# A change to a kernel

A Trainium2 kernel in Tile. Each change is traced through the code before it is run; then its result is given, and at the end why.

## The inputs

From the reference program:

~~~python
D_MODEL = 1024
BATCH = 1
SEQ = 512
DEPTH = 2
D_FF = 2816
NORM_EPS = 1e-6
FFN_RES_WEIGHT = 0.5
D_CONV = D_MODEL
CONV_WIDTH = 31
CONV_LN_EPS = 1e-5
MLA_HEADS = 8
Q_LORA = 512
KV_LORA = 256
QK_NOPE = 128
QK_ROPE = 64
V_HEAD = 128
ROPE_THETA = 10000.0
Q_BLOCK = 128
IN_COLS = 2 * D_CONV + Q_LORA + KV_LORA + QK_ROPE
OUT_COLS = D_CONV + MLA_HEADS * V_HEAD
RWKV_HEAD = 64
RWKV_HEADS = D_MODEL // RWKV_HEAD
DECAY_LORA = 64
AAA_LORA = 64
GATE_LORA = 128
RWKV_GN_EPS = 64e-5
N_SHIFT_MIX = 6
kernel_name = 'hybrid_conv_mla_rwkv7_macaron'
~~~

The reference program's inputs, by name, type and shape:

~~~text
x: float32 [1, 512, 1024]
positions: int32 [1, 512]
ffn_norm: float32 [2, 2, 1024]
ffn_w_gate: float32 [2, 2, 1024, 2816]
ffn_w_up: float32 [2, 2, 1024, 2816]
ffn_w_down: float32 [2, 2, 2816, 1024]
mix_norm_even: float32 [1, 1024]
w_in: float32 [1, 1024, 2880]
conv_w: float32 [1, 31, 1024]
conv_b: float32 [1, 1024]
conv_ln_g: float32 [1, 1024]
conv_ln_b: float32 [1, 1024]
q_norm: float32 [1, 512]
w_uq: float32 [1, 512, 1536]
kv_norm: float32 [1, 256]
w_ukv: float32 [1, 256, 2048]
w_out: float32 [1, 2048, 1024]
mix_norm_odd: float32 [1, 1024]
time_mu: float32 [1, 6, 1024]
w_r: float32 [1, 1024, 1024]
w_k: float32 [1, 1024, 1024]
w_v: float32 [1, 1024, 1024]
w_o: float32 [1, 1024, 1024]
w0: float32 [1, 1024]
w1: float32 [1, 1024, 64]
w2: float32 [1, 64, 1024]
a0: float32 [1, 1024]
a1: float32 [1, 1024, 64]
a2: float32 [1, 64, 1024]
g1: float32 [1, 1024, 128]
g2: float32 [1, 128, 1024]
k_k: float32 [1, 1024]
k_a: float32 [1, 1024]
r_k: float32 [1, 16, 64]
ln_x_g: float32 [1, 1024]
ln_x_b: float32 [1, 1024]
final_norm: float32 [1024]
~~~

## The kernel

This version passes the check below. Parts that the changes do not touch are left out, as marked.

~~~python
from contextlib import ExitStack, contextmanager
from itertools import zip_longest
import numpy as np
import concourse.bass as bass
import concourse.tile as tile
from concourse import mybir
from concourse.masks import make_identity
F32 = mybir.dt.float32
F32R = mybir.dt.float32r
I32 = mybir.dt.int32
AF = mybir.ActivationFunctionType
ALU = mybir.AluOpType
AX = mybir.AxisListType
P = 128
T = 512
D = 1024
KD = D // P
DFF = 2816
NJ = DFF // P
NORM_EPS = 1e-6
C = 64
NC = T // C
RAW, UNIT = 8, 4
CONV_STEPS = 0, 1, 1, 2, 3, 4, 5, 6
FIRST = 2
MIX_GROUPS = 1, 1, 1, 1, 1, 3
RWKV_GROUPS = 4, 4
PROJ_GROUPS = {"w_k": (2, 2, 2, 2), "w_r": (2, 2, 2, 2), "w_v": (2, 2, 2, 2)}
DECAY = float(np.exp(-0.5))
ROWS = slice(0, 64), slice(64, P)
class Weights:
    def __init__(self, k, src, nblocks, name):
        self.k, self.src, self.n, self.name = k, src, nblocks, name
        self.q = self.loaded = 0
        self.raws, self.raw, self.hi, self.lo = [], None, None, None
    def load(self):
        k, q = self.k, self.loaded
        u, c, m = q // 16, q % 16, min(RAW, self.n - q)
        raw = k.wpool.tile([P, RAW * P], F32, tag="raw", name=f"{self.name}r{q}", bufs=k.nraw)
        k.nc.sync.dma_start(out=raw[:, : m * P], in_=self.src[u, :, c * P : (c + m) * P])
        self.raws.append(raw)
        self.loaded += m
    def next(self, n=1):
        k, nc, q = self.k, self.k.nc, self.q
        if q % RAW == 0:
            if self.loaded == q:
                self.load()
            self.raw = self.raws.pop(0)
        if q % UNIT == 0:
            m = min(UNIT, self.n - q)
            part = self.raw[:, (q % RAW) * P : (q % RAW + m) * P]
            self.hi = k.wpool.tile([P, UNIT * P], F32R, tag="whi", name=f"{self.name}h{q}", bufs=k.nsplit)
            self.lo = k.wpool.tile([P, UNIT * P], F32R, tag="wlo", name=f"{self.name}l{q}", bufs=k.nsplit)
            nc.scalar.copy(out=self.hi[:, : m * P], in_=part)
            nc.vector.tensor_sub(self.lo[:, : m * P], part, self.hi[:, : m * P].bitcast(F32))
        self.q += n
        s = slice((q % UNIT) * P, (q % UNIT + n) * P)
        return self.hi[:, s], self.lo[:, s]
class Trunk:
    def __init__(self, tc, ctx, vecs):
        self.tc, self.nc = tc, tc.nc
        nc = self.nc
        self.cpool = ctx.enter_context(tc.tile_pool(name="consts", bufs=1))
        self.dram = ctx.enter_context(tc.tile_pool(name="scratch", bufs=1, space=bass.MemoryType.DRAM))
        self.vecs, self.vec = vecs, {}
        self.load_vectors(self.cpool, "norms")
        self.ident = self.cpool.tile([P, P], F32, name="ident")
        make_identity(nc, self.ident)
        self.ones = self.cpool.tile([P, P], F32, name="ones")
        nc.gpsimd.memset(self.ones, 1.0)
        self.mhalf = self.cpool.tile([P, 8], F32, name="mhalf")
        nc.scalar.activation(out=self.mhalf, in_=self.ones[:, 0:8], func=AF.Copy, scale=-0.5)
        self.rest_mu = self.cpool.tile([P, 6 * KD], F32, name="rest_mu")
        nc.vector.tensor_scalar(out=self.rest_mu, in0=self.col("time_mu", 0, 6 * KD), scalar1=-1.0, scalar2=1.0, op0=ALU.mult, op1=ALU.add)
        self.x = [self.cpool.tile([P, T], F32, name=f"x{f}") for f in range(KD)]
        self.n = 0
        self.nraw, self.nsplit = 3, 4
        self.wpool = ctx.enter_context(tc.tile_pool(name="weights", bufs=1))
        self.xpool = ctx.enter_context(tc.tile_pool(name="operands", bufs=1))
    @contextmanager
    def phase(self, name, bufs, banks):
        self.bufs = bufs
        with self.tc.tile_pool(name=name, bufs=1, reuse_waits="tile") as self.apool:
            with self.psum_banks(name, banks):
                yield
    @contextmanager
    def psum_banks(self, name, banks):
        self.banks = banks
        with self.tc.tile_pool(name=name + "_ps", bufs=1, space=bass.MemoryType.PSUM, reuse_waits="tile") as self.ps:
            yield
    def tile(self, name, tag="t", dt=F32, n=T):
        self.n += 1
        if tag == "xs":
            return self.xpool.tile([P, n], dt, tag=tag, name=f"{name}_{self.n}", bufs=16)
        return self.apool.tile([P, n], dt, tag=tag, name=f"{name}_{self.n}", bufs=self.bufs[tag])
    def small(self, name, n=4, dt=F32):
        self.n += 1
        return self.apool.tile([P, n], dt, tag=f"s{n}", name=f"{name}_{self.n}", bufs=self.bufs.get(f"s{n}", 8))
    def psum(self, name, tag="ps"):
        self.n += 1
        return self.ps.tile([P, T], F32, tag=tag, name=f"{name}_{self.n}", bufs=self.banks[tag])
    def col(self, name, k=0, n=1):
        part, c, _ = COLS[name]
        return self.vec[part][:, c + k : c + k + n]
    def load_vectors(self, pool, part):
        cols = PARTS[part]
        t = pool.tile([P, cols.stop - cols.start], F32, tag="vec", name="vec_" + part, bufs=1)
        self.nc.sync.dma_start(out=t, in_=self.vecs[:, cols])
        self.vec[part] = t
    def product(self, out, w, x, start, stop):
        nc = self.nc
        (wh, wl), (xh, xl) = w, x
        nc.tensor.matmul(out, lhsT=wh, rhs=xh, start=start, stop=False)
        nc.tensor.matmul(out, lhsT=wh, rhs=xl, start=False, stop=False)
        nc.tensor.matmul(out, lhsT=wl, rhs=xh, start=False, stop=stop)
    def split(self, src, name, tag):
        hi, lo = self.tile(name + "h", tag, F32R), self.tile(name + "l", tag, F32R)
        self.nc.scalar.copy(out=hi, in_=src)
        self.nc.vector.tensor_sub(lo, src, hi.bitcast(F32))
        return hi, lo
    def sum_squares(self, tiles, tag="t"):
        nc = self.nc
        sqs = []
        for x in tiles:
            sq = self.tile("sq", tag)
            nc.scalar.activation(out=sq, in_=x, func=AF.Square)
            if len(sqs) == 2:
                nc.vector.tensor_add(sqs[0], sqs[0], sqs.pop())
            sqs.append(sq)
        return sqs
    def token_mean(self, addends, count, tag="pt", eps=0.0):
        nc = self.nc
        ps = self.psum("tf", tag)
        for i, a in enumerate(addends):
            for b in range(4):
                nc.tensor.matmul(ps[:, b : b + 1], lhsT=a[:, b * P : (b + 1) * P], rhs=self.ones[:, 0:1],
                                 start=i + b == 0, stop=(i == len(addends) - 1), skip_group_check=True)
        m = self.small("tm")
        nc.vector.tensor_scalar(out=m, in0=ps[:, 0:4], scalar1=1.0 / count, scalar2=eps, op0=ALU.mult, op1=ALU.add)
        return m
    def inv_root(self, m, r=None):
        r = self.small("ir") if r is None else r
        self.nc.gpsimd.tensor_tensor(out=r, in0=m, in1=self.mhalf[:, 0:4], op=ALU.pow)
        return r
    def spread_psum(self, r, tag="t", bank="pt"):
        nc = self.nc
        dg = self.tile("dg", tag)
        for b in range(4):
            nc.vector.tensor_scalar_mul(dg[:, b * P : (b + 1) * P], self.ident, r[:, b : b + 1])
        ps = self.psum("bc", bank)
        nc.tensor.matmul(ps, lhsT=self.ones, rhs=dg, start=True, stop=True)
        return ps
    def await_norm(self, gain, last=False):
        self.n += 1
        self.gain, self.last, self.xs = gain, last, []
        self.squares = [self.cpool.tile([P, T], F32, tag="r", name=f"r{self.n}", bufs=2)]
    def finished(self, f):
        nc = self.nc
        g = self.col(self.gain, f)
        sq = self.tile("sq") if f else self.squares[0]
        if self.last:
            self.xs.append(self.tile("xg", "xs"))
        else:
            self.xs.append((self.tile("xh", "xs", F32R), self.tile("xl", "xs", F32R)))
            hi, lo = self.xs[-1]
            nc.scalar.activation(out=hi, in_=self.x[f], func=AF.Copy, scale=g)
            nc.vector.scalar_tensor_tensor(out=lo, in0=self.x[f], scalar=g, in1=hi.bitcast(F32), op0=ALU.mult, op1=ALU.subtract)
        nc.scalar.activation(out=sq, in_=self.x[f], func=AF.Square)
        if self.last:
            nc.scalar.activation(out=self.xs[f], in_=self.x[f], func=AF.Copy, scale=g)
        if self.last and f == KD - 1:
            self.squares.append(sq)
        elif f:
            nc.vector.tensor_add(self.squares[0], self.squares[0], sq)
    def norm_column(self):
        rcol = self.cpool.tile([P, 4], F32, tag="rcol", name=f"rcol{self.n}", bufs=2)
        return self.inv_root(self.token_mean(self.squares, D, eps=NORM_EPS), rcol)
    def norm(self):
        rcol = self.norm_column()
        self.nc.vector.tensor_copy(self.squares[0], self.spread_psum(rcol))
        return self.squares[0], rcol
    def ffn(self, name, w_gu, w_down, coming, x=None, out=None):
        with self.phase(name, {"h": 2 * NJ, "t": 10}, {"ps": 6, "pt": 2}):
            gu = Weights(self, w_gu, 2 * NJ * KD, name + "gu")
            if x is not None:
                for f in range(KD):
                    self.nc.sync.dma_start(out=self.x[f], in_=x[:, f, :])
                    if f in (0, 2, 4):
                        gu.load()
                    self.finished(f)
            self.ffn_body(name, gu, w_down, coming, out)
    def dense_group(self, n, w, xs, tag="ps"):
        out = [self.psum("grp", tag) for _ in range(n)]
        for k, x in enumerate(xs):
            for ps in out:
                self.product(ps, w.next(), x, k == 0, k == len(xs) - 1)
        return out
    def ffn_body(self, name, gu, w_down, coming, out):
        nc = self.nc
        xs = self.xs
        dn = Weights(self, w_down, NJ * KD, name + "dn")
        first = self.dense_group(2 * FIRST, gu, xs)
        r, _ = self.norm()
        hs = []
        for j in range(NJ):
            if j < FIRST:
                ps = first[2 * j : 2 * j + 2]
            else:
                ps = [self.psum("g"), self.psum("u")]
                for p in ps:
                    self.dense(p, gu, xs)
            t = self.tile("t")
            nc.vector.tensor_mul(t, ps[0], r)
            s = self.tile("s")
            nc.scalar.activation(out=s, in_=t, func=AF.Silu)
            h = self.tile("h")
            nc.vector.tensor_mul(h, s, ps[1])
            hs.append(self.split(h, "h", "h"))
        self.await_norm(*coming)
        for f in range(KD):
            p = self.psum("d")
            self.dense(p, dn, hs)
            t = self.tile("t")
            nc.vector.scalar_tensor_tensor(out=t, in0=p, scalar=0.5, in1=r, op0=ALU.mult, op1=ALU.mult)
            nc.vector.tensor_add(self.x[f], self.x[f], t)
            self.finished(f)
            if self.last and f == 5:
                half = self.turned(0)
        if self.last:
            self.final(out, half)
    def rope_tables(self, pos):
        nc = self.nc
        pi = self.tile("pos", dt=I32)
        nc.sync.dma_start(out=pi, in_=pos.partition_broadcast(P))
        a, n, c = self.tile("ang"), self.tile("turn"), self.tile("red")
        self.cos, self.sin = self.tile("cos", "a"), self.tile("sin", "a")
        nc.vector.tensor_copy(a, pi)
        nc.vector.tensor_scalar_mul(a, a, self.col("inv_freq"))
        magic = 1.5 * 2.0**23
        nc.vector.tensor_scalar(out=n, in0=a, scalar1=1 / (2 * np.pi), scalar2=magic, op0=ALU.mult, op1=ALU.add)
        nc.vector.tensor_scalar_add(n, n, -magic)
        c1 = 6.28125
        c2 = float(np.float32(np.floor((2 * np.pi - c1) * 2**20) / 2**20))
        for part in (c1, c2, 2 * np.pi - c1 - c2):
            nc.vector.scalar_tensor_tensor(out=a, in0=n, scalar=-part, in1=a, op0=ALU.mult, op1=ALU.add)
        nc.vector.tensor_scalar(out=a, in0=a, scalar1=3.1415925, scalar2=-3.1415925, op0=ALU.min, op1=ALU.max)
        nc.vector.scalar_tensor_tensor(out=c, in0=a, scalar=-1.0, in1=a, op0=ALU.mult, op1=ALU.max)
        nc.scalar.activation(out=self.sin, in_=a, func=AF.Sin, scale=self.col("sign"))
        nc.scalar.activation(out=self.cos, in_=c, func=AF.Sin, scale=-1.0, bias=self.col("half_pi"))
    def rope(self, src, out):
        nc = self.nc
        sw, t = self.tile("sw"), self.tile("rt")
        nc.scalar.copy(out=sw[0:64, :], in_=src[64:128, :])
        nc.scalar.copy(out=sw[64:128, :], in_=src[0:64, :])
        nc.vector.tensor_mul(t, src, self.cos)
        nc.vector.tensor_mul(sw, sw, self.sin)
        nc.vector.tensor_add(out, t, sw)
    def latent(self, zs, gain, r, rcol):
        nc = self.nc
        m = self.token_mean(self.sum_squares(zs, "ln"), len(zs) * P, "pt")
        v, f = self.small("lv"), self.small("lf")
        nc.vector.tensor_mul(v, m, rcol)
        nc.vector.tensor_mul(v, v, rcol)
        nc.vector.tensor_scalar_add(v, v, NORM_EPS)
        nc.vector.tensor_mul(f, self.inv_root(v), rcol)
        rho = self.tile("rho", "ln")
        nc.vector.tensor_copy(rho, self.spread_psum(f, "ln", "pt"))
        out = []
        for k, z in enumerate(zs):
            nc.vector.scalar_tensor_tensor(out=z, in0=z, scalar=self.col(gain, k), in1=rho, op0=ALU.mult, op1=ALU.mult)
            out.append(self.split(z, "lat", "a"))
        return out
    def dense(self, out, w, xs):
        for i, x in enumerate(xs):
            self.product(out, w.next(), x, i == 0, i == len(xs) - 1)
    def mixer(self, pos, *args):
        with self.phase("mixer", {"a": 33, "cv": KD + 1, "hp": 2, "p": 8, "t": 5, "ln": 3, "s1": 12}, {"ps": 3, "sc": 2, "pt": 2, "wo": 1}):
            self.load_vectors(self.apool, "mixer")
            self.rope_tables(pos)
            self.hd = self.dram.tile([KD, P, 2, T // 2 + 3], F32, name="hd")
            self.causal_mask()
            self.mixer_body(*args)
    def causal_mask(self):
        nc = self.nc
        self.mask = self.apool.tile([P, T], F32, tag="mask", name="mask", bufs=1)
        nc.gpsimd.memset(self.mask, 0.0)
        nc.gpsimd.affine_select(out=self.mask[:, T - P :], in_=self.mask[:, T - P :], pattern=[[-1, P]],
                                compare_op=ALU.is_ge, fill=-1e30, base=0, channel_multiplier=1)
    def shifted(self, c, pa, t):
        h = self.tile("hp", "hp", n=T + 6).rearrange("p (f u) -> p f u", f=2)
        self.nc.gpsimd.memset(h[:, :, 0:3], 0.0)
        pa, t = (x.rearrange("p (u f) -> p f u", f=2) for x in (pa, t))
        self.nc.vector.scalar_tensor_tensor(out=h[:, :, 3:], in0=pa, scalar=0.5, in1=t, op0=ALU.mult, op1=ALU.mult)
        self.nc.sync.dma_start(out=self.hd[c], in_=h)
    def conv_taps(self, c):
        nc = self.nc
        n, row = T // 2, T // 2 + 3
        ps, e = self.psum("cv", "pt"), self.tile("ce", "p")
        out = self.tile("cv", "cv")
        for half in range(2):
            part = slice(n * half, n * half + n)
            d = self.tile("cd", "a")
            shape = [P, 16, 16, 2]
            nc.vector.tensor_mul(d.rearrange("p (m i f) -> p m i f", i=16, f=2),
                                 self.col("conv_t", 64 * c + 32 * half, 32).rearrange("p (m f) -> p m f", f=2).unsqueeze(2).to_broadcast(shape),
                                 self.col("diag", 0, 16).unsqueeze(1).unsqueeze(3).to_broadcast(shape))
            xs = []
            for i in range(4):
                if i % 2 == 0:
                    x = self.tile("cx", "a")
                xs.append(x[:, n * (i % 2) : n * (i % 2) + n])
                src = self.hd[c, 64 * half + 16 * i : 64 * half + 16 * i + 16]
                nc.sync.dma_start(out=xs[i], in_=bass.AP(src.tensor, src.offset, [[row, 32], [1, 4], [1, n]]))
            for m in range(4):
                for i in range(4):
                    nc.tensor.matmul(ps[32 * i : 32 * i + 32, n * half + 4 * m : n * half + n], lhsT=d[:, 128 * i + 32 * m : 128 * i + 32 * m + 32],
                                     rhs=xs[i][:, : n - 4 * m], start=m == 0, stop=m == 3, skip_group_check=True)
            nc.scalar.activation(out=e[:, part], in_=ps[:, part], func=AF.Identity, bias=self.col("conv_b", 2 * c + half))
            nc.sync.dma_start(out=out[ROWS[half]], in_=e[:, part])
        return out
    def mixer_body(self, w_in, w_uq, w_uk, w_uv, w_out_attn, w_out_conv, coming):
        nc = self.nc
        scale = (128 + 64) ** -0.5
        xs = self.xs
        w = Weights(self, w_in, 23 * KD, "win")
        z = []
        first = self.dense_group(3, w, xs)
        r, rcol = self.norm()
        for i in range(6):
            if i < 3:
                ps = first[i]
            else:
                ps = self.psum("lat")
                self.dense(ps, w, xs)
            z.append(self.tile("z", "p"))
            nc.scalar.copy(out=z[i], in_=ps)
        ps = self.psum("kpe")
        self.dense(ps, w, xs)
        kr = self.tile("kr")
        nc.vector.tensor_mul(kr, ps, r)
        self.rope(kr, kr)
        kpe = []
        for par in range(2):
            kpe.append(self.tile("kpe", "a"))
            nc.vector.tensor_scalar_mul(kpe[par], kr, self.col("parity", par))
        cs = []
        for c in range(KD):
            if c == 0:
                xq = self.latent(z[:4], "q_norm", r, rcol)
                xkv = self.latent(z[4:], "kv_norm", r, rcol)
            pa, pg = self.psum("ca"), self.psum("cg", "sc")
            self.dense(pa, w, xs)
            self.dense(pg, w, xs)
            t = self.tile("gl")
            nc.vector.tensor_mul(t, pg, r)
            nc.scalar.activation(out=t, in_=t, func=AF.Tanh, scale=0.5)
            nc.vector.scalar_tensor_tensor(out=t, in0=t, scalar=1.0, in1=r, op0=ALU.add, op1=ALU.mult)
            self.shifted(c, pa, t)
            if c:
                cs.append(self.conv_taps(c - 1))
        cs.append(self.conv_taps(KD - 1))
        conv = self.conv_out(cs, w_out_conv)
        next(conv)
        wv = Weights(self, w_uv, 16, "wuv")
        v = [[None] * 2 for _ in range(4)]
        for g in range(2):
            wb = [wv.next(4) for _ in range(2)]
            for b in range(4):
                ps = self.psum("v")
                for k in range(2):
                    xh, xl = (a[:, b * P : (b + 1) * P] for a in xkv[k])
                    wh, wl = wb[k]
                    nc.tensor.matmul(ps, lhsT=xh, rhs=wh, start=(k == 0), stop=False)
                    nc.tensor.matmul(ps, lhsT=xh, rhs=wl, start=False, stop=False)
                    nc.tensor.matmul(ps, lhsT=xl, rhs=wh, start=False, stop=(k == 1))
                v[b][g] = self.tile("v", "a")
                nc.scalar.copy(out=v[b][g], in_=ps)
        wq, wk = Weights(self, w_uq, 12 * 4, "wuq"), Weights(self, w_uk, 16, "wuk")
        def scores(h):
            nonlocal qpe
            if h % 2 == 0:
                ps = self.psum("qpe")
                self.dense(ps, wq, xq)
                qpe = self.tile("qpe", "p")
                self.rope(ps, qpe)
            psq, psk = self.psum("qn"), self.psum("kn")
            self.dense(psq, wq, xq)
            self.dense(psk, wk, xkv)
            qn, kn = self.tile("qn", "p"), self.tile("kn", "p")
            nc.scalar.copy(out=qn, in_=psq)
            nc.scalar.copy(out=kn, in_=psk)
            out = []
            for i in range(4):
                n, q = (i + 1) * P, slice(i * P, (i + 1) * P)
                ps = self.psum("sc", "sc")
                nc.tensor.matmul(ps[:, :n], lhsT=qn[:, q], rhs=kn[:, :n], start=True, stop=False)
                nc.tensor.matmul(ps[:, :n], lhsT=qpe[:, q], rhs=kpe[h % 2][:, :n], start=False, stop=True)
                p = self.tile("p", "p")
                low, den = self.small("low", 1), self.small("den", 1)
                nc.vector.tensor_tensor_reduce(out=p[:, :n], in0=ps[:, :n], in1=self.mask[:, T - n :], scale=-scale,
                                               scalar=3e38, op0=ALU.add, op1=ALU.min, accum_out=low)
                nc.scalar.activation(out=p[:, :n], in_=p[:, :n], func=AF.Exp, scale=-1.0, bias=low, accum_out=den)
                nc.vector.reciprocal(den, den)
                nc.scalar.activation(out=p[:, :n], in_=p[:, :n], func=AF.Copy, scale=den)
                out.append(p)
            return out
        def values(h, probs):
            po = self.psum("o")
            for i, p in enumerate(probs):
                n, q = (i + 1) * P, slice(i * P, (i + 1) * P)
                pt = self.psum("pt", "pt")
                for b in range(i + 1):
                    nc.tensor.transpose(pt[:, b * P : (b + 1) * P], p[:, b * P : (b + 1) * P], self.ident)
                pT = self.tile("pT")
                nc.scalar.copy(out=pT[:, :n], in_=pt[:, :n])
                for b in range(i + 1):
                    nc.tensor.matmul(po[:, q], lhsT=v[b][h // 4][:, (h % 4) * P : (h % 4 + 1) * P],
                                     rhs=pT[:, b * P : (b + 1) * P], start=(b == 0), stop=(b == i))
            return self.split(po, "o", "xs")
        qpe, os = None, []
        probs = scores(0)
        for h in range(8):
            after = scores(h + 1) if h < 7 else None
            os.append(values(h, probs))
            probs = after
            for _ in range(CONV_STEPS.count(h)):
                next(conv)
        for _ in conv:
            pass
        wo = Weights(self, w_out_attn, KD * KD, "woa")
        self.await_norm(*coming)
        self.close(wo, os, MIX_GROUPS, "ps")
    def close(self, w, xs, groups, tag, old=None):
        f = 0
        for n in groups:
            for ps in self.dense_group(n, w, xs, tag):
                self.nc.vector.tensor_add(self.x[f], (old or self.x)[f], ps)
                self.finished(f)
                f += 1
    def conv_out(self, cs, w_out):
        nc = self.nc
        total = self.tile("cs", "ln")
        nc.vector.tensor_add(total, cs[0], cs[1])
        for a in cs[2:7]:
            nc.vector.tensor_add(total, total, a)
        mu = self.spread_psum(self.token_mean([total, cs[7]], D, "wo"), "ln", "wo")
        for a in cs:
            nc.vector.tensor_sub(a, a, mu)
        rs = self.spread_psum(self.inv_root(self.token_mean(self.sum_squares(cs, "ln"), D, "wo", 1e-5)), "ln", "wo")
        ys = []
        for c, a in enumerate(cs):
            nc.vector.scalar_tensor_tensor(out=a, in0=a, scalar=self.col("conv_ln_g", c), in1=rs, op0=ALU.mult, op1=ALU.mult)
            y, hi, lo = self.tile("cy"), self.tile("cyh", "cv", F32R), self.tile("cyl", "a", F32R)
            nc.scalar.activation(out=y.rearrange("p (u f) -> p f u", f=2), in_=a.rearrange("p (f u) -> p f u", f=2), func=AF.Silu,
                                 bias=self.col("conv_ln_b", c))
            nc.scalar.copy(out=hi, in_=y)
            nc.vector.tensor_sub(lo, y, hi.bitcast(F32))
            ys.append((hi, lo))
        yield
        wo = Weights(self, w_out, KD * KD, "woc")
        for f in range(KD):
            ps = self.psum("wo", "wo")
            self.dense(ps, wo, ys)
            nc.vector.tensor_add(self.x[f], self.x[f], ps)
            yield
    def time_mix(self, src, coming):
        bufs = {"t": 13, "s": 6, "mx": 2, "q": 4, "so0": 2, "so1": 2, "m": 3}
        with self.phase("rwkv", bufs, {"ps": 2, "xy": 4, "pt": 2}):
            self.load_vectors(self.apool, "rwkv")
            self.recur(*self.time_mix_inputs(src), coming)
    def keep(self, name, dt=F32, n=T):
        return self.apool.tile([P, n], dt, tag=name, name=name, bufs=1)
    def time_mix_inputs(self, src):
        nc = self.nc
        def derived(name, src, mul, add):
            out = self.keep(name, n=src.shape[1])
            nc.vector.tensor_scalar(out=out, in0=src, scalar1=mul, scalar2=add, op0=ALU.mult, op1=ALU.add)
            return out
        self.half_w0 = derived("half_w0", self.col("w0", 0, KD), 0.5, 0.0)
        self.half_a0 = derived("half_a0", self.col("a0", 0, KD), 0.5, 0.0)
        self.half_ka = derived("half_ka", self.col("k_a", 0, KD), 0.5, 0.0)
        self.rest_ka = derived("rest_ka", self.col("k_a", 0, KD), -0.5, 1.0)
        self.neg_kk = derived("neg_kk", self.col("k_k", 0, KD), -1.0, 0.0)
        self.resets = self.apool.tile([P, T], F32, tag="resets", name="resets", bufs=1)
        nc.gpsimd.memset(self.resets, 1.0)
        nc.gpsimd.memset(self.resets[:, ::C], 0.0)
        self.zero = self.keep("zero", n=2)
        nc.gpsimd.memset(self.zero, 0.0)
        self.pc = self.keep("pc", n=KD * NC).rearrange("p (f c) -> p f c", f=KD)
        self.kbd = self.dram.tile([NC, 2, P, 4, 2, C], F32, name="kbd")
        self.ard = self.dram.tile([NC // 2, 4, P, 2, 2, 2 * C], F32, name="ard")
        self.ebd, self.ud = (self.dram.tile([NC // 2, 2, P, 4, 2 * C], F32, name=n) for n in ("ebd", "ud"))
        self.ld = [self.dram.tile([C, 2, 4, NC, C], F32, name=f"ld{g}") for g in range(2)]
        self.td = [self.dram.tile([P, 32, 32], F32, name=f"td{g}") for g in range(2)]
        self.tnd = [self.dram.tile([64, 32, 32], F32, name=f"tnd{g}") for g in range(2)]
        spill = self.dram.tile([KD, P, T], F32, name="spill")
        for k in range(KD):
            self.nc.sync.dma_start(out=spill[k], in_=self.x[k])
        hid, hg = self.lora_hidden(src["w_lora1"])
        xn = self.x
        w = {n: Weights(self, src[n], m, n) for n, m in
             (("w_r", 64), ("w_k", 64), ("w_v", 64), ("w_o", 64), ("w_g2", 8))}
        high = self.tc.high_priority
        self.yall = self.keep("ys", n=KD * T).rearrange("p (f t) -> p f t", f=KD)
        self.ys = [self.yall[:, f] for f in range(KD)]
        uv = self.keep("uv", n=KD * 2 * T).rearrange("p (f t) -> p f t", f=KD)
        self.pb, self.uv = uv, uv.rearrange("p f (c j v) -> p f c j v", c=NC, j=2)
        k, r, v = (self.project(xn, m, w[n], PROJ_GROUPS[n]) for m, n in ((2, "w_k"), (0, "w_r"), (3, "w_v")))
        raw, *wa = (self.tile("wa", "q", dt, n=KD * P) for dt in (F32, F32R, F32R))
        self.nc.sync.dma_start(out=raw, in_=src["w_wa"])
        nc.scalar.copy(out=wa[0], in_=raw)
        nc.vector.tensor_sub(wa[1], raw, wa[0].bitcast(F32))
        vectors = []
        for f in range(KD):
            nc.scalar.copy(out=self.ys[f], in_=next(k))
            with high():
                vectors.append(self.decays(f, [t[:, f * P : (f + 1) * P] for t in wa], hid))
                if f:
                    self.chunk_vectors(f - 1, *vectors[f - 1])
        with high():
            self.chunk_vectors(7, *vectors[7])
        for f in range(KD):
            ps = next(r)
            with high():
                self.readout(f, self.receptance(f, ps, self.tile("ro", "s")))
            if f in (0, 4):
                self.solve(f // 4)
        for f in range(KD):
            ps = next(v)
            with high():
                self.values(f, ps)
                if f in (3, 5):
                    self.merge(f // 5)
        return hg, w, spill
    def gates(self, hg, w):
        nc = self.nc
        self.gate = []
        for f in range(KD):
            ps = self.psum("g2", "xy")
            self.product(ps, w.next(), hg, True, True)
            if f % 2 == 0:
                self.gate.append(self.tile("gate", "q", n=2 * T).rearrange("p (f t) -> p f t", f=2))
            nc.scalar.activation(out=self.gate[f // 2][:, f % 2], in_=ps, func=AF.Copy, scale=self.col("ln_x_g", f))
            nc.vector.scalar_tensor_tensor(out=self.ys[f], in0=self.ys[f], scalar=self.col("ln_x_b", f), in1=ps, op0=ALU.add, op1=ALU.mult)
    def time_mix_output(self, w, spill, coming):
        nc = self.nc
        old = []
        for k in range(KD):
            old.append(self.tile("xo"))
            self.nc.sync.dma_start(out=old[k], in_=spill[k])
        gated = []
        for f in range(KD):
            gated.append(self.split(self.ys[f], "yo", "xs"))
        self.await_norm(*coming)
        self.close(w, gated, RWKV_GROUPS, "xy", old)
    def project(self, xn, m, w, groups):
        xs = []
        for n in groups:
            out = [self.psum("pr", "xy") for _ in range(n)]
            for k in range(KD):
                if len(xs) <= k:
                    xs.append(self.mix_tile(xn, m, k))
                for ps in out:
                    self.product(ps, w.next(), xs[k], k == 0, k == KD - 1)
            yield from out
    def mix_tile(self, xn, i, k):
        c = KD * i + k
        nc = self.nc
        hi, lo = (self.tile(n, "xs", F32R) for n in ("xmh", "xml"))
        t = self.tile("mx", "mx")
        nc.scalar.activation(out=t, in_=xn[k], func=AF.Copy, scale=self.rest_mu[:, c : c + 1])
        nc.vector.scalar_tensor_tensor(out=t[:, 1:], in0=xn[k][:, : T - 1], scalar=self.col("time_mu", c), in1=t[:, 1:],
                                       op0=ALU.mult, op1=ALU.add)
        nc.scalar.copy(out=hi, in_=t)
        nc.vector.tensor_sub(lo, t, hi.bitcast(F32))
        return hi, lo
    def decays(self, f, w, hid):
        nc = self.nc
        pw, pa = self.psum("w", "xy"), self.psum("a", "xy")
        for n, (wp, hp) in enumerate(((0, 0), (0, 1), (1, 0))):
            for ps, q in zip((pw, pa), ROWS):
                nc.tensor.matmul(ps, lhsT=w[wp][q], rhs=hid[hp][q], start=n == 0, stop=n == 2)
        k = self.ys[f]
        s, a, gate, nkk = (self.tile(n) for n in ("s", "a", "gate", "nkk"))
        nc.scalar.activation(out=s, in_=pw, func=AF.Tanh, scale=0.5, bias=self.half_w0[:, f : f + 1])
        nc.scalar.activation(out=a, in_=pa, func=AF.Tanh, scale=0.5, bias=self.half_a0[:, f : f + 1])
        nc.vector.tensor_scalar(out=s, in0=s, scalar1=0.5, scalar2=0.5, op0=ALU.mult, op1=ALU.add)
        nc.vector.tensor_tensor_scan(out=s, data0=self.resets, data1=s, initial=0.0, op0=ALU.mult, op1=ALU.add)
        nc.scalar.activation(out=nkk, in_=k, func=AF.Copy, scale=self.neg_kk[:, f : f + 1])
        nc.scalar.activation(out=gate, in_=a, func=AF.Identity, scale=self.half_ka[:, f : f + 1], bias=self.rest_ka[:, f : f + 1])
        nc.vector.tensor_mul(k, k, gate)
        nc.scalar.activation(out=gate, in_=nkk, func=AF.Square)
        n = self.small("nk", 8)
        nc.vector.tensor_scalar_max(n, self.head_sums(gate), 1e-24)
        nc.gpsimd.tensor_tensor(out=n, in0=n, in1=self.mhalf, op=ALU.pow)
        return s, a, gate, nkk, n
    def chunk_vectors(self, f, c, a, e, nkk, n):
        nc = self.nc
        g, i = f // 4, f % 4
        pd, be = self.pb[:, f, :T], self.pb[:, f, T:]
        nc.scalar.activation(out=pd, in_=c, func=AF.Exp, scale=-DECAY)
        nc.scalar.activation(out=c, in_=c, func=AF.Exp, scale=DECAY)
        nc.gpsimd.tensor_copy(self.pc[:, f, :], pd[:, C - 1 :: C])
        nc.scalar.copy(out=e.rearrange("p (h v) -> p h v", v=64), in_=n.unsqueeze(2).to_broadcast([P, 8, 64]))
        inv = self.psum("sp", "pt")
        for b in range(4):
            nc.tensor.transpose(inv[:, b * P : (b + 1) * P], e[:, b * P : (b + 1) * P], self.ident)
        nc.vector.tensor_mul(nkk, nkk, inv)
        nc.vector.scalar_tensor_tensor(out=a, in0=a, scalar=1.0, in1=nkk, op0=ALU.add, op1=ALU.mult)
        nc.vector.scalar_tensor_tensor(out=be, in0=a, scalar=-0.5, in1=c, op0=ALU.mult, op1=ALU.mult)
        al, pv = (t.rearrange("p (c t) -> p c t", c=NC) for t in (nkk, pd))
        nc.vector.tensor_mul(al[:, :, 1:], al[:, :, 1:], pv[:, :, : C - 1])
        nc.vector.tensor_mul(c, c, self.ys[f])
        self.by_chunk(self.ard[:, f // 2, :, f % 2, 0], nkk)
        for j in range(2):
            r = ROWS[j]
            self.by_chunk(self.kbd[:, g, r, i, j], c[r])
            self.by_chunk(self.kbd[:, g, r, i, 1 - j], be[r])
# ... lines 619 to 621 left out
    def receptance(self, f, pr, ro):
        nc = self.nc
        nc.vector.scalar_tensor_tensor(out=self.ys[f], in0=pr, scalar=self.col("r_k", f), in1=self.ys[f], op0=ALU.mult, op1=ALU.mult)
        nc.vector.tensor_mul(ro, pr, self.pb[:, f, :T])
        return ro
    def readout(self, f, ro):
        nc = self.nc
        self.by_chunk(self.ard[:, f // 2, :, f % 2, 1], ro)
        eb = self.tile("eb", "s")
        nc.vector.tensor_mul(eb.rearrange("p (c t) -> p c t", c=NC), self.chunk_products(self.pb[:, f, T:], ro).rearrange("p (c t) -> p c t", c=NC),
                             self.col("mask", C, C).unsqueeze(1).to_broadcast([P, NC, C]))
        self.by_chunk(self.ebd[:, f // 4, :, f % 4], eb)
    def by_chunk(self, out, t):
        self.nc.sync.dma_start(out=out.rearrange("c p t -> p c t"), in_=t.rearrange("p (c t) -> p c t", c=out.shape[0]))
    def chunk_products(self, a, b):
        ps = self.psum("ab")
        for c in range(NC):
            t = slice(c * C, c * C + C)
            for j in range(2):
                self.nc.tensor.matmul(ps[ROWS[1 - j], t], lhsT=a[ROWS[j], t], rhs=b[ROWS[j], t], start=True, stop=True)
        return ps
    def solve(self, g):
        nc = self.nc
        lt = self.tile("ls", "q", n=1024).rearrange("p (s t) -> p s t", s=32)
        tt = self.tile("ts", "q", n=1024).rearrange("p (s t) -> p s t", s=32)
# ... lines 647 to 651 left out
        for j in range(31):
            shape = [P, j + 1, 31 - j]
            o = self.tile("so", f"so{g}", n=256)[:, : (j + 1) * (31 - j)].rearrange("p (s t) -> p s t", s=j + 1)
# ... lines 655 to 657 left out
        for h in range(4):
            t = slice(8 * h, 8 * h + 8)
            tn = self.tile("tn", f"so{g}", n=256).rearrange("p (t s) -> p t s", s=32)
            nc.scalar.copy(out=tn[0:64], in_=tt[0:64, :, t].rearrange("p s t -> p t s"))
            self.nc.sync.dma_start(out=self.tnd[g][:, t], in_=tn[0:64])
    def merge(self, g):
        nc = self.nc
        us = [self.tile("u", "q", n=2 * T).rearrange("p (x t) -> p x t", t=C) for _ in range(2)]
# ... lines 666 to 671 left out
        lq, tq, uq, zq = (self.tile(n).rearrange("p (x t) -> p x t", t=32) for n in ("lq", "tq", "uq", "zq"))
# ... lines 673 to 677 left out
        ps = self.psum("z")
# ... lines 679 to 683 left out
        for n in range(4):
            q, j = slice(32 * n, 32 * n + 32), n // 2
            rows = slice(64 - 64 * j, 96 - 64 * j)
            ps = self.psum("u", "pt")
            for x in range(16):
                nc.tensor.matmul(ps[rows, 32 * x : 32 * x + 32], lhsT=zq[q, x], rhs=uq[q, x], start=True, stop=True)
# ... lines 690 to 692 left out
    def values(self, f, pv):
# ... lines 694 to 697 left out
        vf = self.tile("vf")
        nc.scalar.copy(out=vf, in_=pv)
        ps = self.psum("vt")
# ... lines 701 to 705 left out
        for j in range(2):
            h = slice(64 * j, 64 * j + 64)
            nc.scalar.copy(out=uv[h, :, j], in_=ps[h].rearrange("p (c v) -> p c v", c=NC))
        ps = self.psum("bo", "pt")
        nc.tensor.matmul(ps, lhsT=self.col("same", 0, P), rhs=self.ys[f], start=True, stop=True)
        y = self.ys[f]
        nc.vector.tensor_mul(y, vf, ps)
    def head_sums(self, x):
        ps = self.psum("hs")
        for b in range(4):
            self.nc.tensor.matmul(ps[:, 2 * b : 2 * b + 2], lhsT=x[:, b * P : (b + 1) * P], rhs=self.col("same", 0, P)[:, ::64],
                                  start=True, stop=True)
        return ps[:, 0:8]
    def lora_hidden(self, w_lora):
        nc = self.nc
        raw = [self.wpool.tile([P, RAW * P], F32, tag="raw", name=f"wl1_{h}", bufs=self.nraw) for h in range(2)]
# ... lines 722 to 724 left out
        for k in range(KD):
            w = raw[k // 4][:, (k % 4) * 256 : (k % 4 + 1) * 256]
            for shift in range(2):
                wm = self.wpool.tile([P, UNIT * P], F32R, tag=("whi", "wlo")[shift], name=f"wm{k}{shift}", bufs=self.nsplit)
# ... lines 729 to 743 left out
        t = self.tile("hid")
        hid, gate = ([self.keep(n + p, F32R) for p in "hl"] for n in ("hid", "hg"))
        def combine(t, cur, prev):
            before = self.tile("hp")
            nc.vector.tensor_mul(t, cur, r)
            nc.vector.tensor_mul(before, prev, r)
            nc.vector.tensor_add(t[:, 1:], t[:, 1:], before[:, : T - 1])
# ... lines 751 to 754 left out
        t = self.tile("hg")
# ... lines 756 to 761 left out
    def recur(self, hg, w, spill, coming):
        nc = self.nc
        lo, hi = ROWS
        pairs = [(i, j, ROWS[j], ROWS[1 - j]) for i in range(4) for j in range(2)]
        states = [[self.x[2 * n + b].rearrange("p (i j v) -> p i j v", i=4, j=2) for b in range(2)] for n in range(2)]
# ... lines 767 to 771 left out
        def load(p, b):
            ar = [self.tile("ar", "xs").rearrange("p (i j t) -> p i j t", i=2, j=2) for _ in range(2)]
            eb = self.tile("ebt", "xs").rearrange("p (i t) -> p i t", i=4)
            for t, src in ((ar[0], self.ard[p, 2 * b]), (ar[1], self.ard[p, 2 * b + 1]), (eb, self.ebd[p, b])):
                self.nc.sync.dma_start(out=t, in_=src)
            loaded[b] = ar, eb
        def load_inverse(p, b):
            inverse[b] = self.tile("ut", "xs").rearrange("p (i t) -> p i t", i=4)
            self.nc.sync.dma_start(out=inverse[b], in_=self.ud[p, b])
        def half(t, r=slice(0, P)):
            return t[r, 0:256].rearrange("p (i v) -> p i v", i=4)
        def before(c, b):
            kb = self.tile("kb", "s").rearrange("p (i j t) -> p i j t", i=4, j=2)
# ... lines 785 to 792 left out
            bt = self.tile("bt")
# ... lines 794 to 797 left out
            m = half(self.tile("m", "m", n=256))
            ps = ps.rearrange("p (i t) -> p i t", i=4)
            def mask(r, part):
                return self.col("mask", C * part, C)[r].unsqueeze(1).to_broadcast([r.stop - r.start, 4, C])
# ... lines 802 to 806 left out
            for i in range(4):
                nc.tensor.matmul(xy[lo, P * i : P * i + P], lhsT=m[:, i], rhs=self.uv[:, 4 * b + i, c].rearrange("p j v -> p (j v)"),
                                 start=i == 0, stop=False, skip_group_check=True)
            nc.tensor.matmul(xy[hi, 0:2], lhsT=m[:, 0], rhs=self.zero, start=True, stop=False, skip_group_check=True)
            return [a[:, :, :, now] for a in ar], kb, bt, xy
        def chain(c, b, ar, kb, bt, xy):
# ... lines 813 to 817 left out
            y, sq, xp = self.tile("y"), self.tile("ysq"), self.tile("xp")
# ... lines 819 to 824 left out
            for j in range(2):
                nc.scalar.copy(out=half(xp, ROWS[1 - j]), in_=xv[lo, :, j])
            yield
            tx = self.psum("tx", "pt")
            for i, j, r, x in pairs:
                nc.tensor.matmul(tx[x, 64 * i : 64 * i + 64], lhsT=u[x, i], rhs=xp[x, 64 * i : 64 * i + 64], start=True, stop=True)
# ... lines 831 to 833 left out
            yield
            ds = self.psum("ds", "pt")
            for i, j, r, x in pairs:
                nc.tensor.matmul(ds[r, 64 * i : 64 * i + 64], lhsT=bt[:, P * i + 64 * j : P * i + 64 * j + 64], rhs=self.uv[:, 4 * b + i, c, j],
# ... lines 838 to 846 left out
            for i, j, r, x in pairs:
                nc.tensor.matmul(xv[hi, i, j], lhsT=kb[:, i, j], rhs=self.uv[:, 4 * b + i, c, j], start=False, stop=True,
                                 skip_group_check=True)
            for j in range(2):
                nc.scalar.copy(out=half(y, ROWS[j]), in_=xv[hi, :, j])
            nc.scalar.activation(out=half(sq), in_=half(y), func=AF.Square)
            n = self.small("gn", 4)
# ... lines 854 to 858 left out
        def after(c, b):
            yt, y = self.psum("yt", "pt"), ys.pop((c, b))
            for r in ROWS:
                for i in range(4):
                    nc.tensor.matmul(yt[r, 64 * i : 64 * i + 64], lhsT=y[r, 64 * i : 64 * i + 64], rhs=self.ident[r, r], start=True, stop=True,
                                     is_transpose=r.start == 0)
            g = self.tile("gy")
            fs, ts = slice(4 * b, 4 * b + 4), slice(c * C, c * C + C)
            for i in range(2):
                nc.vector.tensor_mul(half(g)[:, 2 * i : 2 * i + 2], half(yt)[:, 2 * i : 2 * i + 2], self.gate[2 * b + i][:, :, ts])
            nc.vector.tensor_add(self.yall[:, fs, ts], self.yall[:, fs, ts], half(g))
# ... lines 870 to 880 left out
    def turned(self, h):
        ps = [self.psum("xt", "ps" if h == 0 or b < 3 else "pt") for b in range(4)]
        for i in range(4):
            for b in range(4):
                self.nc.tensor.transpose(ps[b][:, i * P : (i + 1) * P], self.xs[4 * h + i][:, b * P : (b + 1) * P], self.ident)
        return ps
    def final(self, out, ps):
        nc = self.nc
        r = self.norm_column()
        ps += self.turned(1)
        for i, p in enumerate(ps):
            h, b = i // 4, i % 4
            y = self.tile("y")
            if i % 2:
                nc.scalar.activation(out=y, in_=p, func=AF.Copy, scale=r[:, b : b + 1])
            else:
                nc.vector.tensor_scalar_mul(y, p, r[:, b : b + 1])
            nc.sync.dma_start(out=out[b * P : (b + 1) * P, h * T : (h + 1) * T], in_=y)
def trunk(tc, ins, out):
    with ExitStack() as ctx:
        k = Trunk(tc, ctx, ins["vecs"])
        k.await_norm("ffn_norm00")
        k.ffn("ffn00", ins["gu00"], ins["dn00"], ("mix_norm_even",), ins["x"])
        k.mixer(ins["positions"], *(ins[n] for n in ("w_in", "w_uq", "w_uk", "w_uv", "w_out_attn", "w_out_conv")), ("ffn_norm01",))
        k.ffn("ffn01", ins["gu01"], ins["dn01"], ("ffn_norm10",))
        k.ffn("ffn10", ins["gu10"], ins["dn10"], ("mix_norm_odd",))
        k.time_mix(ins, ("ffn_norm11",))
        k.ffn("ffn11", ins["gu11"], ins["dn11"], ("final_norm", True), out=out)
COLS = {}
PARTS = {
    "norms": [(f"ffn_norm{l}{i}", KD) for l in range(2) for i in range(2)] + [(n, KD) for n in ("final_norm", "mix_norm_even", "mix_norm_odd")] + [("time_mu", 6 * KD)],
    "mixer": [("conv_t", 64 * KD), ("diag", 16), ("conv_b", 2 * KD), ("conv_ln_g", KD), ("conv_ln_b", KD), ("q_norm", 4),
              ("kv_norm", 2), ("inv_freq", 1), ("sign", 1), ("half_pi", 1), ("parity", 2)],
    "rwkv": [("w0", KD), ("a0", KD), ("k_k", KD), ("k_a", KD), ("r_k", KD),
             ("ln_x_g", KD), ("ln_x_b", KD), ("mask", P), ("center", P), ("same", P)],
}
def _col_layout():
    n = 0
    for part, names in PARTS.items():
        start = n
        for name, width in names:
            COLS[name] = part, n - start, n
            n += width
        PARTS[part] = slice(start, n)
    return n
NCOLS = _col_layout()
def pack_vectors(inp):
    v = np.zeros((P, NCOLS), np.float32)
    def put(name, rows):
        a = np.asarray(rows, np.float32)
        v[:, COLS[name][2] : COLS[name][2] + a.shape[1]] = a
    def channels(name, a):
        put(name, np.asarray(a).reshape(-1, P).T)
# ... lines 934 to 952 left out
    same = p[:, None] // 64 == p[None, :] // 64
# ... lines 954 to 961 left out
def pack_blocks(blocks):
    out = np.zeros((-(-len(blocks) // 16), P, 2048), np.float32)
    for q, b in enumerate(blocks):
        out[q // 16, :, (q % 16) * P : (q % 16 + 1) * P] = b
    return out
def grouped(outputs, nk, *sizes):
    n = 0
    while n < len(outputs):
        size, *sizes = sizes or [1]
        yield from ((k, o) for k in range(nk) for o in outputs[n : n + size])
        n += size
def pack_weights(inp):
    def block(w, k, c):
        return w[k * P : (k + 1) * P, c * P : (c + 1) * P]
# ... lines 976 to 1014 left out
def kernel(**inputs):
# ... lines 1016 to 1023 left out
    ins = {k: nc.dram_tensor(k, a.shape, mybir.dt.from_np(a.dtype), kind="ExternalInput").ap() for k, a in arrays.items()}
    out = nc.dram_tensor("out", (T, D), F32, kind="ExternalOutput").ap()
    with tile.TileContext(nc, schedule_with_timeline_sim=True) as tc:
        trunk(tc, ins, out)
    r = run_bass_kernel_spmd(nc, [arrays], core_ids=[0])
    return np.ascontiguousarray(r.results[0]["out"]).reshape(1, T, D)
~~~

## The check

Each version is built for the chip and then run in the instruction-level simulator with its race detector on. The run must end, and the outputs must be finite and agree with the reference within bounds. A version can fail by a data race, a semaphore race, a deadlock, NaN or inf, wrong values, a read of memory that it has not written, or a refusal by the build. The simulator fills memory that was never written with NaN and refuses most reads of bytes that still belong to an earlier tile. Tile gives a tile its slot at its first write; tiles of one tag take their slots in the order in which the code first writes them, while other ready work may be reordered; a deadlock over slots is found when the kernel is built.

## Change 1, to the kernel above

~~~diff
--- before.py
+++ after.py
@@ -274,7 +274,7 @@
         for i, x in enumerate(xs):
             self.product(out, w.next(), x, i == 0, i == len(xs) - 1)
     def mixer(self, pos, *args):
-        with self.phase("mixer", {"a": 33, "cv": KD + 1, "hp": 2, "p": 8, "t": 5, "ln": 3, "s1": 12}, {"ps": 3, "sc": 2, "pt": 2, "wo": 1}):
+        with self.phase("mixer", {"a": 14, "cx": 9, "cy": KD, "yy": 2, "cv": KD + 1, "hp": 2, "p": 8, "t": 5, "ln": 3, "s1": 12}, {"ps": 3, "sc": 2, "pt": 2, "wo": 1}):
             self.load_vectors(self.apool, "mixer")
             self.rope_tables(pos)
             self.hd = self.dram.tile([KD, P, 2, T // 2 + 3], F32, name="hd")
@@ -299,7 +299,7 @@
         out = self.tile("cv", "cv")
         for half in range(2):
             part = slice(n * half, n * half + n)
-            d = self.tile("cd", "a")
+            d = self.tile("cd", "cx")
             shape = [P, 16, 16, 2]
             nc.vector.tensor_mul(d.rearrange("p (m i f) -> p m i f", i=16, f=2),
                                  self.col("conv_t", 64 * c + 32 * half, 32).rearrange("p (m f) -> p m f", f=2).unsqueeze(2).to_broadcast(shape),
@@ -307,7 +307,7 @@
             xs = []
             for i in range(4):
                 if i % 2 == 0:
-                    x = self.tile("cx", "a")
+                    x = self.tile("cx", "cx")
                 xs.append(x[:, n * (i % 2) : n * (i % 2) + n])
                 src = self.hd[c, 64 * half + 16 * i : 64 * half + 16 * i + 16]
                 nc.sync.dma_start(out=xs[i], in_=bass.AP(src.tensor, src.offset, [[row, 32], [1, 4], [1, n]]))
@@ -373,7 +373,7 @@
                     nc.tensor.matmul(ps, lhsT=xh, rhs=wh, start=(k == 0), stop=False)
                     nc.tensor.matmul(ps, lhsT=xh, rhs=wl, start=False, stop=False)
                     nc.tensor.matmul(ps, lhsT=xl, rhs=wh, start=False, stop=(k == 1))
-                v[b][g] = self.tile("v", "a")
+                v[b][g] = self.tile("v", "cx")
                 nc.scalar.copy(out=v[b][g], in_=ps)
         wq, wk = Weights(self, w_uq, 12 * 4, "wuq"), Weights(self, w_uk, 16, "wuk")
         def scores(h):
@@ -450,7 +450,7 @@
         ys = []
         for c, a in enumerate(cs):
             nc.vector.scalar_tensor_tensor(out=a, in0=a, scalar=self.col("conv_ln_g", c), in1=rs, op0=ALU.mult, op1=ALU.mult)
-            y, hi, lo = self.tile("cy"), self.tile("cyh", "cv", F32R), self.tile("cyl", "a", F32R)
+            y, hi, lo = self.tile("cy", "yy"), self.tile("cyh", "cv", F32R), self.tile("cyl", "cy", F32R)
             nc.scalar.activation(out=y.rearrange("p (u f) -> p f u", f=2), in_=a.rearrange("p (f u) -> p f u", f=2), func=AF.Silu,
                                  bias=self.col("conv_ln_b", c))
             nc.scalar.copy(out=hi, in_=y)
~~~

### Trace

1. Hunks in order.
 - `mixer` phase: tag "a" goes from 33 slots to 14; new tags "cx" 9, "cy" `KD` = 8, "yy" 2.
 - `conv_taps`: `d`, [128, 512] F32, moves from "a" to "cx".
 - `conv_taps`: `x`, the same shape, moves from "a" to "cx".
 - `mixer_body`: the eight `v[b][g]` tiles move from "a" to "cx".
 - `conv_out`: `y` moves from "t" to "yy"; `lo` moves from "a" to "cy"; `hi` stays in "cv".
 - No PSUM bank, semaphore, shape or index is altered.

2. Space. Before, "a" held 33 slots. After, 14 + 9 + 8 + 2 = 33 slots of T × 4 = 2048 bytes per partition. "t" stays at 5 and "cv" at 9. Growth is zero bytes.

3. Tags. `tile` looks up `self.bufs[tag]`, and the phase dictionary now has "cx", "cy" and "yy". Every changed call uses one of these names. `conv_taps` and `conv_out` run only inside the mixer phase, so no lookup misses.

4. "cx" in `conv_taps`. Each half writes one `d` and two `x` tiles, so a call writes 6 and the eight calls write 48. Each tile's readers are the 16 matmuls of its own half. On the first trip, tiles 1 to 6 take free slots. Call 1 takes slots 7 to 9, then reuses those of call 0's first half once its matmuls are done, and nothing later is needed for that release. The last trip is the same. This closes.

5. "cx" for `v`. After the last `conv_taps(KD - 1)`, eight `v` tiles are written and stay live until `values(7)`. No further "cx" tile is asked for, and 8 fit in 9. The earlier conv tiles are released by their matmuls into the "pt" banks, which do not depend on `v`.

6. "cy" and "yy". `lo` is written 8 times, one per c, and is read by the woc products until the last f; 8 slots hold all 8. `y` is read by `nc.scalar.copy(out=hi, in_=y)` and by the `tensor_sub`. With 2 slots, the `y` of c = 2 needs only the c = 0 pair finished. That pair needs a "cv" slot for `hi` (nine slots, eight held by `cs`): the ninth serves c = 0, and each later `hi` can take the slot of an `a` already read by its Silu. This closes.

7. Does 14 cover what remains in "a"? The first writes, in code order:
 - `self.cos, self.sin = self.tile("cos", "a"), self.tile("sin", "a")`: 2, running total 2.
 - `kpe.append(self.tile("kpe", "a"))` for two parities: 2, total 4.
 - `xq = self.latent(z[:4], ...)` with `out.append(self.split(z, "lat", "a"))`; `split` makes hi and lo, so 4 × 2 = 8, total 12.
 - `xkv = self.latent(z[4:], ...)`: 2 × 2 = 4, total 16.
 The old 33 agrees: 16 here, 8 `lo`, 8 `v`, and one to spare. The new tag has 14, so `xkv[0]` hi and lo take slots 13 and 14, while `xkv[1]` hi and lo are tiles 15 and 16.

8. Can one of the 14 be released before `xkv[1]` is written?
 - cos and sin are read by `self.rope(ps, qpe)` in `scores(h)` for h = 0, 2, 4, 6.
 - `kpe[0]` is read until `scores(6)` and `kpe[1]` until `scores(7)`.
 - The xq tiles are read by `self.dense(psq, wq, xq)` up to h = 7.
 - The `xkv[0]` tiles are read by the `v` loop and by `self.dense(psk, wk, xkv)` up to h = 7.
 Every one is still due a read in `scores(6)` or `scores(7)`.

9. Could those reads run first by reordering? The `v` products iterate `for k in range(2)` over `xkv[k]`, so each "ps" bank of the eight `v` products closes only after `xkv[1]` is read. The "ps" tag has 3 banks, first written in code order. The "qpe" banks of h = 0 to 6 come after all eight `v` banks, and the fourth `v` bank already needs one of the first three evacuated. `scores(0)` also needs `psk`, which reads `xkv[1]`. So the last reads of cos and sin wait on `xkv[1]`, and `xkv[1]` waits for a slot that frees only after such reads. The cycle is closed on every order.

10. The left-out lines in `recur`, `solve`, `merge` and the others belong to the later phase or to packing; none releases a mixer "a" tile.

11. Weighing. Space, tag names and the "cx", "cy" and "yy" rotations close. The one fault is 16 simultaneously live tiles in 14 slots of "a", certain on any schedule and met while slots are assigned. No bad data can arise earlier, since the build finds the slot cycle. The forecast is a deadlock reported when the kernel is built.

Verdict before the run: it deadlocks (chance of passing: 3 in 100).

### Result

The version deadlocked.

~~~text
DeadlockException: Deadlock detected!
Tile lath_283_3185 (needed by I-3187, InstTensorCopy from kernel.py::118) is waiting for a slot of tag 'a' of pool 'mixer' (bufs=14); all of that tag's slots are held by cos_227_2783, kpe_249_3085, kpe_250_3087, lath_263_3128, lath_265_3133, lath_267_3138, lath_269_3143, lath_281_3180, latl_264_3129, latl_266_3134, latl_268_3139, latl_270_3144, latl_282_3181, sin_228_2784.
Tile wuqh0_4479 (needed by I-4481, InstTensorCopy from kernel.py::54) is waiting for a slot of tag 'whi' of pool 'weights' (bufs=4); all of that tag's slots are held by wuvh0_4386, wuvh12_4436, wuvh4_4390, wuvh8_4432.
Tile wocr0_4685 (needed by I-4686, InstDMACopy from kernel.py::40) is waiting for a slot of tag 'raw' of pool 'weights' (bufs=3); all of that tag's slots are held by wukr0_4521, wuqr0_4477, wuqr8_4579.
Tile v_437_4421 (needed by I-4422, InstMatmult from kernel.py::373) is waiting for a slot of tag 'ps' of pool 'mixer_ps' (bufs=3); all of that tag's slots are held by v_431_4394, v_433_4403, v_435_4412.
If the tiles on a line above must be live at the same time, raise bufs= for their tag or give some of them another tag.
  line 1026, in kernel: with tile.TileContext(nc, schedule_with_timeline_sim=True) as tc:
~~~

## Trying a fix

Steps 7 to 9 found it: the 14 holders of 'a' are cos, sin, two kpe and five latent pairs up to lath_281 and latl_282; waiting lath_283 is `xkv[1]`. Tag "a" needs 16; one slot each from "cx" and "yy" keeps the total at 33.

~~~diff
--- before.py
+++ after.py
@@ -275,5 +275,5 @@
             self.product(out, w.next(), x, i == 0, i == len(xs) - 1)
     def mixer(self, pos, *args):
-        with self.phase("mixer", {"a": 14, "cx": 9, "cy": KD, "yy": 2, "cv": KD + 1, "hp": 2, "p": 8, "t": 5, "ln": 3, "s1": 12}, {"ps": 3, "sc": 2, "pt": 2, "wo": 1}):
+        with self.phase("mixer", {"a": 16, "cx": KD, "cy": KD, "yy": 1, "cv": KD + 1, "hp": 2, "p": 8, "t": 5, "ln": 3, "s1": 12}, {"ps": 3, "sc": 2, "pt": 2, "wo": 1}):
             self.load_vectors(self.apool, "mixer")
             self.rope_tables(pos)
~~~

All 16 long-lived "a" tiles now have slots, and 16 + 8 + 8 + 1 = 33 keeps the space. "cx" at 8 holds the eight `v` tiles exactly and exceeds the three tiles of one convolution half. "yy" at 1 makes each `y` wait for the previous copy and subtraction, which need no later `y`. The remaining risk is a slot cycle across tags that the first deadlock hid; none is seen in the printed lines. Chance of passing: 94 in 100.

The patched version passed the check.

The run confirms that 16 slots of "a", 8 of "cx" and 1 of "yy" build and pass together; neither cut was tested alone, and nothing was run on a chip. The patch cures the fault and keeps all four separate tags. It gives up one spare "cx" slot and any overlap of two `y` tiles. Moving `y` back to "t" could instead have kept "cx" at 9 within 33, untested.

## Why change 1 failed

A tag needs at least as many slots as it has tiles whose last reads cannot come before the last of them is first written. Here the demand comes from the rope tables, both `kpe` tiles and the hi and lo of every `split` in `latent`. The starting kernel was protected by its 33 slots, which these tiles shared with `lo`, `v` and the conv tiles.

On a chip. The build stops while the instructions are being ordered, so no program exists and nothing reaches a chip.

The trace in hindsight. The verdict of a deadlock was right. Step 7 decided it by counting the tiles, and steps 8 and 9 showed that no holder's last read can come before `xkv[1]`.

Step 4 is false where it says "Each tile's readers are the 16 matmuls of its own half": that holds for `d`, but each `x` tile carries two values of i and is read by 2 × 4 = 8 matmuls. Its release argument is unaffected. Step 5 is false where it says that the eight `v` tiles stay live until `values(7)`: `values` reads `v[b][h // 4]`, so the four tiles of g = 0 are last read in `values(3)`. Its count still holds, since eight tiles fit in nine slots even if none is released. The judgement of steps 4 to 6 that "cx", "cy" and "yy" close is supported by the patched version, which passes with one slot fewer in "cx" and in "yy" and the same count in "cy".

To carry over. When a shared tag is split and its slot count cut, list each tile left in it with its last reader. At each first write, count the new tile and the earlier ones whose last read cannot come before that write, and take the largest count; here the hi and lo of every `split` count separately.
